# A change to a kernel

A Trainium2 kernel in Tile for eight cores. Each change is traced through the code before it is run; then its result is given, and at the end why.

## The reference

~~~python
import math
import jax, jax.numpy as jnp
from jax import lax
import numpy as np
D_MODEL = 1024
BATCH = 1
SEQ = 256
DEPTH = 2
N_MIXERS = 2
N_CONV_LAYERS = (DEPTH + N_MIXERS - 1) // N_MIXERS
N_ATTN_LAYERS = DEPTH // N_MIXERS
CONV_WIDTH = 3
N_HEADS = 16
N_KV_HEADS = 4
HEAD_DIM = D_MODEL // N_HEADS
GROUP = N_HEADS // N_KV_HEADS
WINDOW = 128
BLOCK = 128
NEG_INF = -1e30
N_BUCKETS = 32
MAX_DISTANCE = 128
PEER_HEADS = 8
N_KEYS = 128
N_EXPERTS = N_KEYS * N_KEYS
PEER_TOPK = 16
QUERY_DIM = 256
SUB_DIM = QUERY_DIM // 2
PEER_CHUNK = 128
RMS_EPS = 1e-6
kernel_name = "hybrid_conv_swa_peer_encoder"
def _rmsnorm(x, g):
    xf = x.astype(jnp.float32)
    y = xf * lax.rsqrt(jnp.mean(xf * xf, axis=-1, keepdims=True) + RMS_EPS)
    return (y * g.astype(jnp.float32)).astype(x.dtype)
def _short_conv_mixer(x, w_in, w_conv, w_out):
    gate_b, gate_c, h = jnp.split(x @ w_in, 3, axis=-1)
    y = lax.conv_general_dilated(
        gate_c * h, w_conv[:, None, :].astype(h.dtype),
        window_strides=(1,), padding=((CONV_WIDTH // 2, CONV_WIDTH // 2),),
        dimension_numbers=("NWC", "WIO", "NWC"), feature_group_count=D_MODEL)
    return (gate_b * y) @ w_out
def _t5_bucket(rel):
    half = N_BUCKETS // 2
    max_exact = half // 2
    ret = jnp.where(rel > 0, half, 0)
    n = jnp.abs(rel)
    nf = jnp.maximum(n, 1).astype(jnp.float32)
    large = max_exact + (jnp.log(nf / max_exact) / math.log(MAX_DISTANCE / max_exact)
                         * (half - max_exact)).astype(jnp.int32)
    large = jnp.minimum(large, half - 1)
    return ret + jnp.where(n < max_exact, n, large)
def _windowed_gqa(x, w_qkv, sink, w_o, rel_bias):
    bsz, s, _ = x.shape
    nb = s // BLOCK
    qkv = x @ w_qkv
    q = qkv[..., :N_HEADS * HEAD_DIM].reshape(bsz, nb, BLOCK, N_KV_HEADS, GROUP, HEAD_DIM)
    k = qkv[..., N_HEADS * HEAD_DIM:(N_HEADS + N_KV_HEADS) * HEAD_DIM].reshape(bsz, s, N_KV_HEADS, HEAD_DIM)
    v = qkv[..., (N_HEADS + N_KV_HEADS) * HEAD_DIM:].reshape(bsz, s, N_KV_HEADS, HEAD_DIM)
    def band(t):
        tp = jnp.pad(t, ((0, 0), (BLOCK, BLOCK), (0, 0), (0, 0)))
        tb = tp.reshape(bsz, nb + 2, BLOCK, N_KV_HEADS, HEAD_DIM)
        return jnp.concatenate([tb[:, :-2], tb[:, 1:-1], tb[:, 2:]], axis=2)
    kw, vw = band(k), band(v)
    scores = jnp.einsum("bnqhgd,bnkhd->bnhgqk", q, kw).astype(jnp.float32) / math.sqrt(HEAD_DIM)
    qi = jnp.arange(BLOCK)[:, None]
    kj = jnp.arange(3 * BLOCK)[None, :]
    rel = kj - BLOCK - qi
    bias = rel_bias[_t5_bucket(rel)].astype(jnp.float32)
    bias = jnp.transpose(bias, (2, 0, 1)).reshape(N_KV_HEADS, GROUP, BLOCK, 3 * BLOCK)
    kpos = jnp.arange(nb)[:, None] * BLOCK - BLOCK + jnp.arange(3 * BLOCK)[None, :]
    valid = (jnp.abs(rel) <= WINDOW)[None] & ((kpos >= 0) & (kpos < s))[:, None, :]
    logits = jnp.where(valid[None, :, None, None], scores + bias, NEG_INF)
    sink_logit = jnp.broadcast_to(sink.astype(jnp.float32).reshape(N_KV_HEADS, GROUP, 1, 1),
                                  logits.shape[:-1] + (1,))
    probs = jax.nn.softmax(jnp.concatenate([logits, sink_logit], axis=-1), axis=-1)[..., :-1]
    out = jnp.einsum("bnhgqk,bnkhd->bnqhgd", probs.astype(vw.dtype), vw)
    return out.reshape(bsz, s, N_HEADS * HEAD_DIM) @ w_o
def _peer(xn, w_q, subkeys, u_tab, v_tab):
    bsz, s, d = xn.shape
    t = xn.reshape(-1, d)
    n_tok = t.shape[0]
    q = (t @ w_q).reshape(n_tok, PEER_HEADS, 2, SUB_DIM)
    sc = jnp.einsum("thpd,hpnd->thpn", q, subkeys).astype(jnp.float32)
    sv, si = lax.top_k(sc, PEER_TOPK)
    cand = (sv[:, :, 0, :, None] + sv[:, :, 1, None, :]).reshape(n_tok, PEER_HEADS, PEER_TOPK * PEER_TOPK)
    cidx = (si[:, :, 0, :, None] * N_KEYS + si[:, :, 1, None, :]).reshape(n_tok, PEER_HEADS, PEER_TOPK * PEER_TOPK)
    top_v, pos = lax.top_k(cand, PEER_TOPK)
    idx = jnp.take_along_axis(cidx, pos, axis=-1)
    g = jax.nn.softmax(top_v, axis=-1)
    n_chunks = n_tok // PEER_CHUNK
    n_sel = PEER_HEADS * PEER_TOPK
    def expert_block(args):
        xc, ic, gc = args
        u = jnp.take(u_tab, ic, axis=0)
        h = jnp.einsum("cd,ced->ce", xc, u)
        a = gc.astype(xc.dtype) * jax.nn.gelu(h, approximate=False)
        return jnp.einsum("ce,ced->cd", a, jnp.take(v_tab, ic, axis=0))
    out = lax.map(expert_block, (t.reshape(n_chunks, PEER_CHUNK, d),
                                 idx.reshape(n_chunks, PEER_CHUNK, n_sel),
                                 g.reshape(n_chunks, PEER_CHUNK, n_sel)))
    return out.reshape(bsz, s, d)
def setup_float32(seed: int = 0) -> dict:
    key = jax.random.key(0)
    ks = jax.random.split(key, 20)
    D = D_MODEL
    nrm = lambda k, shape, scale: jax.random.normal(k, shape, jnp.float32) * scale
    qkv_cols = (N_HEADS + 2 * N_KV_HEADS) * HEAD_DIM
    return {
        "x": nrm(ks[0], (BATCH, SEQ, D), 1.0),
        "conv_norm_g": 1.0 + nrm(ks[1], (N_CONV_LAYERS, D), 0.02),
        "conv_w_in": nrm(ks[2], (N_CONV_LAYERS, D, 3 * D), D ** -0.5),
        "conv_w": nrm(ks[3], (N_CONV_LAYERS, CONV_WIDTH, D), CONV_WIDTH ** -0.5),
        "conv_w_out": nrm(ks[4], (N_CONV_LAYERS, D, D), D ** -0.5),
        "attn_norm_g": 1.0 + nrm(ks[5], (N_ATTN_LAYERS, D), 0.02),
        "attn_w_qkv": nrm(ks[6], (N_ATTN_LAYERS, D, qkv_cols), D ** -0.5),
        "attn_sink": nrm(ks[7], (N_ATTN_LAYERS, N_HEADS), 0.5),
        "attn_w_o": nrm(ks[8], (N_ATTN_LAYERS, N_HEADS * HEAD_DIM, D), (N_HEADS * HEAD_DIM) ** -0.5),
        "rel_bias": nrm(ks[9], (N_BUCKETS, N_HEADS), 0.1),
        "ffn_norm_g": 1.0 + nrm(ks[10], (DEPTH, D), 0.02),
        "peer_w_q": nrm(ks[11], (DEPTH, D, PEER_HEADS * QUERY_DIM), D ** -0.5),
        "peer_subkeys": nrm(ks[12], (DEPTH, PEER_HEADS, 2, N_KEYS, SUB_DIM), SUB_DIM ** -0.5),
        "peer_u": nrm(ks[13], (DEPTH, N_EXPERTS, D), D ** -0.5),
        "peer_v": nrm(ks[14], (DEPTH, N_EXPERTS, D), D ** -0.5),
        "final_norm_g": 1.0 + nrm(ks[15], (D,), 0.02),
    }
def reference_float32(x, conv_norm_g, conv_w_in, conv_w, conv_w_out, attn_norm_g, attn_w_qkv,
              attn_sink, attn_w_o, rel_bias, ffn_norm_g, peer_w_q, peer_subkeys,
              peer_u, peer_v, final_norm_g):
    for i in range(DEPTH):
        j = i // N_MIXERS
        if i % N_MIXERS == 0:
            x = x + _short_conv_mixer(_rmsnorm(x, conv_norm_g[j]), conv_w_in[j], conv_w[j], conv_w_out[j])
        else:
            x = x + _windowed_gqa(_rmsnorm(x, attn_norm_g[j]), attn_w_qkv[j], attn_sink[j],
                                  attn_w_o[j], rel_bias)
        x = x + _peer(_rmsnorm(x, ffn_norm_g[i]), peer_w_q[i], peer_subkeys[i], peer_u[i], peer_v[i])
    return _rmsnorm(x, final_norm_g)
_drawn_inputs = setup_float32
def setup_float32(seed=0):
    import zlib
    import numpy as np
    out = dict(_drawn_inputs(seed))
    spreads = {}
    factors = {'attn_norm_g': 8.0,
     'attn_sink': 8.0,
     'rel_bias': 7.997,
     'ffn_norm_g': 8.0,
     'peer_w_q': 3.693,
     'peer_subkeys': 3.701,
     'peer_u': 4.061,
     'peer_v': 3.651,
     'final_norm_g': 2.877}
    for name, (base, spread) in spreads.items():
        noise = np.random.default_rng([zlib.crc32(name.encode()), seed]).standard_normal(out[name].shape)
        drawn = base * np.exp(spread * noise) if base else spread * noise
        out[name] = __import__('jax').numpy.asarray(drawn.astype(out[name].dtype))
    for name, factor in factors.items():
        out[name] = (out[name] * factor).astype(out[name].dtype)
    return out
def setup_inputs():
    return {k: jnp.asarray(v).astype(jnp.bfloat16) for k, v in setup_float32(0).items()}
def reference(**inputs):
    out = reference_float32(**{k: v.astype(jnp.float32) for k, v in inputs.items()})
    return jax.tree.map(lambda v: v.astype(jnp.bfloat16), out)
~~~

## The kernel

This version passes the check below. Parts that the changes do not touch are left out, as marked.

~~~python
import numpy as np
import ml_dtypes
import concourse.bass as bass
from concourse import mybir
from concourse.kernels.custom_comms import mesh
F32 = mybir.dt.float32
F16 = mybir.dt.float16
BF = mybir.dt.bfloat16
U32 = mybir.dt.uint32
I32 = mybir.dt.int32
A = mybir.AluOpType
AF = mybir.ActivationFunctionType
AX = mybir.AxisListType.X
RG = [list(range(8))]
# ... lines 15 to 22 stand in the diff
def input_shard_spec():
    return {
        "conv_w": (None, None, EIGHT),
        "rel_bias": (None, EIGHT),
        "attn_sink": (None, EIGHT),
        "peer_u": (None, EIGHT, None),
        "peer_v": (None, EIGHT, None),
    }
def bias_onehot():
    t = np.zeros((33, 512), np.float32)
    for u in range(511):
        rel = u - 255
        n = abs(rel)
        if n > 128:
            t[32, u] = -8e30
            continue
        b = max(k for k in range(16) if BUCKET_STARTS[k] <= n)
        t[b + (16 if rel > 0 else 0), u] = 8.0
    return t.astype(ml_dtypes.bfloat16)
def kernel(tc, ins, outs):
    nc = tc.nc
    V, S, P, T = nc.vector, nc.scalar, nc.gpsimd, nc.tensor
    out = outs[0]
    import contextlib
    stack = contextlib.ExitStack()
    with stack:
        cp = stack.enter_context(tc.sbuf_pool(name="const", bufs=1))
        wp = stack.enter_context(tc.sbuf_pool(name="wts", bufs=1))
        ap_ = stack.enter_context(tc.sbuf_pool(name="act", bufs=1))
        sp = stack.enter_context(tc.sbuf_pool(name="small", bufs=1))
        ps = stack.enter_context(tc.psum_pool(name="psum", bufs=2))
        dp = stack.enter_context(tc.tile_pool(name="dram", bufs=1, space=bass.MemoryType.DRAM))
# ... lines 55 to 58 left out
        def order(inst, prev):
            if prev is not None:
                tc.add_manual_dep(inst.ins, prev.ins.name, order_dep, reason="stream order")
            return inst
        def bulk(dst, src, depth=DEPTH):
            d = nc.sync.dma_start(out=dst, in_=src)
            if len(chain) >= depth:
                tc.add_manual_dep(d.ins, chain[-depth].ins.name, sync_dep, reason="bulk load pacing")
            chain.append(d)
        xnat = ap_.tile([128, 2, 1024], BF, name="xnat", tag="gsnd")
        for a in range(2):
            nc.sync.dma_start(out=xnat[:, a, :], in_=ins["x"][0, 128 * a : 128 * a + 128, :])
        grow = cp.tile([43, 128], BF, name="grow")
        gconv = cp.tile([11, 128], BF, name="gconv")
        warm = cp.tile([128, 2], F32, name="warm")
        V.memset(warm[:], 0.0)
        S.activation(warm[:, 1:2], warm[:, 0:1], AF.Gelu)
        nc.scalar.dma_start(out=gconv[0:8, :], in_=ins["conv_norm_g"][0, :].rearrange("(a p) -> a p", p=128))
        nc.scalar.dma_start(out=gconv[8:11, :], in_=ins["conv_w"][0, :, :])
        w_in = wp.tile([128, 8, 3, 128], BF, name="w_in", tag="w_a")
# ... lines 79 to 83 left out
        xown = ap_.tile([32, 1024], BF, name="xown", tag="xa")
        nc.sync.dma_start(out=xown[:], in_=ins["x"][0, bass.ds(pid * 32, 32), :])
# ... lines 86 to 88 left out
        rbx = cp.tile([33, 2], BF, name="rbx")
        V.memset(rbx[:], 1.0)
        nc.sync.dma_start(out=rbx[0:32, :], in_=ins["rel_bias"][:, :])
        ohb = sp.tile([33, 512], BF, name="ohb", tag="scs")
        nc.sync.dma_start(out=ohb[:], in_=nc.inline_tensor(bias_onehot(), name="bias_onehot")[:, :])
        snk = cp.tile([128, 2], BF, name="snk")
        nc.sync.dma_start(out=snk[:], in_=ins["attn_sink"][:, :].to_broadcast([128, 2]))
        io_i = cp.tile([128, 128], I32, name="io_i")
        P.iota(io_i[:], pattern=[[1, 128]], base=0, channel_multiplier=0)
        io_p = cp.tile([128, 1], I32, name="io_p")
        P.iota(io_p[:], pattern=[[0, 1]], base=0, channel_multiplier=1)
# ... lines 100 to 103 left out
        idf = cp.tile([128, 128], F32, name="idf")
        V.tensor_scalar(idf[:], io_f[:], io_pf[:, 0:1], None, A.is_equal)
        io_r = cp.tile([128, 1], F32, name="io_r")
        V.tensor_scalar(io_r[:], io_pf[:], -1.0, 127.0, A.mult, A.add)
        idr = cp.tile([128, 128], BF, name="idr")
        V.tensor_scalar(idr[:], io_f[:], io_r[:, 0:1], None, A.is_equal)
        idb = cp.tile([128, 128], BF, name="idb")
        V.tensor_copy(idb[:], idf[:])
        idh = cp.tile([128, 128], F16, name="idh")
        V.tensor_copy(idh[:], idf[:])
        wz = sp.tile([128, 256], BF, name="wz", tag="sq")
        V.memset(wz[:], 0.0)
        wz_ps = ps.tile([128, 256], F32, name="wz_ps", tag="acc", bufs=4)
        for _ in range(14):
            T.matmul(wz_ps[:], wz[:, 0:128], wz[:], start=True, stop=True)
        ones = cp.tile([128, 128], F32, name="ones")
        V.memset(ones[:], LAM / 1024)
        epst = cp.tile([128, 32], F32, name="epst")
        V.memset(epst[:], 8 * EPS)
        iorep = cp.tile([128, 128, 8], F16, name="iorep")
        io16 = cp.tile([128, 16, 32], F16, name="io16")
        P.tensor_copy(io16[:], io_f[:, 0:16].unsqueeze(2).to_broadcast([128, 16, 32]))
        P.tensor_copy(iorep[:], io_f[:, :].unsqueeze(2).to_broadcast([128, 128, 8]))
        cand = cp.tile([128, 2, 136], F32, name="cand")
        P.memset(cand[:], NEG)
        gall = cp.tile([128, 48], F32, name="gall")
        gps = ps.tile([128, 48], BF, name="gps", tag="mm")
        T.transpose(gps[:, 0:11], gconv[:, :], idb[0:11, 0:11])
# ... lines 132 to 151 stand in the diff
                last = op()
            return last
        xh = ap_.tile([128, 2, 8, 256], F16, name="xh", tag="ah")
        ss = cp.tile([128, 2], F32, name="ss")
        junk = sp.tile([128, 2, 1024], BF, name="junk", tag="eq")
        for a in range(2):
            act_last = S.activation(junk[:, a], xnat[:, a, :], AF.Square, accum_out=ss[:, a : a + 1])
        msA = cp.tile([128, 2], F32, name="msA")
        rsA = cp.tile([128, 2], F32, name="rsA")
        steps = [lambda: V.tensor_scalar(msA[:], ss[:], LAM / 1024, LAM * EPS, A.mult, A.add)] + newton_ops(rsA[:], msA[:], 2)
        phA = ap_.tile([128, 1794], F32, name="phA", tag="grcv")
        RB, cv, gb, yv, RB2, zc = (phA[:, 256 * j : 256 * j + 256] for j in range(6))
        zp = phA[:, 1536:1794]
        gp = {g: ps.tile([128, 256], F32, name=f"gp{g}", tag="acc", bufs=4) for g in (1, 2, 0)}
        pe_last = None
        def conv_mm(k, gs):
            last = pe_last
            for g in gs:
                for hl in range(2):
# ... lines 171 to 178 stand in the diff
                for a in range(2):
                    pe_last = order(T.transpose(tp[:, kk, a * 128 : a * 128 + 128], xnat[:, a, k * 128 : k * 128 + 128], idb[:]), pe_last)
            for kk in range(2):
                k = 2 * j + kk
                if j == 0:
                    dve_last = order(V.tensor_scalar(xh[:, 0, k, :], tp[:, kk, :], g_conv[:, k : k + 1], None, A.mult), dve_last)
                else:
                    act_last = order(S.activation(xh[:, 0, k, :], tp[:, kk, :], AF.Copy, scale=g_conv[:, k : k + 1]), act_last)
            for kk in range(2):
                k = 2 * j + kk
# ... lines 189 to 200 stand in the diff
            if k == 0:
                for a in range(2):
                    m = T.matmul(rb_ps[:, a * 128 : a * 128 + 128], rsA[:, a : a + 1].to_broadcast([128, 128]), idf[:], start=True, stop=True)
                    pe_last = order(m, pe_last)
                V.tensor_copy(RB, rb_ps[:])
                V.tensor_tensor(RB2, RB, RB, A.mult)
                V.memset(zp[:, 0:1], 0.0)
                V.memset(zp[:, 257:258], 0.0)
            pe_last = conv_mm(k, (0,))
# ... lines 210 to 228 stand in the diff
        order(V.tensor_copy(snf[:], snk[:].unsqueeze(2).to_broadcast([128, 2, 2])), dve_last)
        nsnf = cp.tile([128, 2, 2], F32, name="nsnf")
        order(V.tensor_scalar(nsnf[:], snf[:], -1.0, None, A.mult), dve_last)
        def a2a_tok(snd):
            rcv = ap_.tile([128, 8, 64], F16, name="sp_rcv")
# ... lines 234 to 250 stand in the diff
                self.rows = rows
# ... lines 252 to 273 stand in the diff
            def rb(self):
                return self.rstd[:].unsqueeze(1).to_broadcast([128, 8, self.w])
        def split_x(nm, xs, npass):
            h0, nh = nm.t0 // 16, nm.w // 16
            vw = lambda a: a.rearrange("p k (h t) -> p h k t", t=16)
            rb = nm.rstd[:].rearrange("p (h t) -> p h t", t=16).unsqueeze(2).to_broadcast([128, nh, 8, 16])
            xg = vw(nm.xg[:])
            hs = slice(h0, h0 + nh)
            V.tensor_tensor(xs[:, hs, 0], xg, rb, A.mult)
            if npass == 2:
                xn = sp.tile([128, nh, 8, 16], F32, name="xn", tag="xn")
                V.tensor_tensor(xn[:], xg, rb, A.mult)
                return V.tensor_tensor(xs[:, hs, 1], xn[:], xs[:, hs, 0], A.subtract)
        def new_xs(npass):
            return ap_.tile([128, 2, npass, 8, 16], F16, name=f"xs{npass}")
        def new_xa(npass):
            return ap_.tile([128, 2, 8, npass, 8, 16], F16, name="xa", tag="xa")
        def gather_all(xs, npass):
            xr = ap_.tile([128, 8, 2, npass, 8, 16], F16, name="xa", tag="xa")
            mesh.tile_mesh_allgather_device(
                tc, xr[:].rearrange("p r a h k t -> p r (a h k t)"), xs[:].rearrange("p a h k t -> p (a h k t)"), "R p f -> S p R f", replica_groups=RG
            )
            return xr[:].rearrange("p r a h k t -> p a r h k t")
        def gather_x(xs, xa, hf):
            mesh.tile_mesh_allgather_device(
                tc, xa[:, hf].rearrange("p r h k t -> p r (h k t)"), xs[:, hf].rearrange("p h k t -> p (h k t)"), "R p f -> S p R f", replica_groups=RG
            )
        rcv = a2a_tok(snd)
        w_o = wp.tile([128, 8, 1024], BF, name="w_o0", tag="w_o")
        for k in range(8):
            bulk(w_o[:, k, :], ins["conv_w_out"][0, k * 128 : k * 128 + 128, :])
        def load_sk(l):
            skn = wp.tile([128, 2, 8, 128], BF, name="skn", tag="skT")
# ... lines 307 to 310 left out
        def load_wq(l):
            wq = wp.tile([128, 8, 2048], BF, name="wq", tag="wq")
# ... lines 313 to 316 left out
        def prep_sk(skn, prev=None):
            skT = skn[:].rearrange("p a b d -> p (a b) d")
            for a in range(2):
                tp = ps.tile([128, 8, 128], BF, name="tps", tag="tr")
                for b in range(8):
                    order(T.transpose(tp[:, b, :], skn[:, a, b, :], idb[:]), prev)
                S.copy(
                    skT[:, a * 8 : a * 8 + 8, :].rearrange("p m (a b) -> p m a b", b=8),
                    tp[:].rearrange("p b (m a) -> p m a b", m=8),
                )
            return skT
        def new_u():
            return [wp.tile([128, 8, 8, 128], BF, name=f"uT{j}", tag=f"uT{j}") for j in range(2)]
# ... lines 330 to 332 left out
        def prep_u(uT, i0, i1, engines, prev=None):
            last = prev
            for i in range(i0, i1):
                blk = uT[i // 8][:, i % 8]
                tp = ps.tile([128, 8, 128], BF, name="tpu", tag="tr")
                for k in range(8):
                    m = T.transpose(tp[:, k, :], blk[:, k, :], idb[:])
                    if k == 0:
                        order(m, last)
                last = m
                if engines[i % len(engines)] == "a":
                    S.copy(blk, tp[:])
                else:
                    V.tensor_copy(blk, tp[:])
            return last
        def load_v(l, after=None):
            vt = wp.tile([128, 16, 1024], BF, name="vt", tag="vt")
# ... lines 350 to 354 left out
        def peer(xt, xs, xa, l, wts, ublocks, early, gamma_next, done):
            skn, wq, uT, vt = wts
            npass = 2 if l == 0 else 1
            ge = ap_.tile([128, 16, 2, 128], F32 if npass == 2 else F16, name="ge", tag="ge")
            def expert_h(i2):
                prep_u(uT, max(2 * i2, ublocks), 2 * i2 + 2, "a")
                hp = ps.tile([128, 2, 256], F32, name="hp", tag="acc", bufs=4)
                for ii in range(2):
                    i = 2 * i2 + ii
                    for k in range(8):
                        for hl in range(npass):
                            mm = T.matmul(
# ... lines 367 to 371 left out
            for i2 in range(early):
                h_last, _ = expert_h(i2)
            skT = prep_sk(skn, h_last) if l == 0 else skn
            W = 32 * npass
            qp = [ps.tile([128, 8, W], F32, name=f"qp{b}", tag="mm") for b in range(2)]
# ... lines 377 to 425 left out
            po = sp.tile([128, 2, 16], U32, name="pos")
            ra = lambda a0, a1, b0, b1: sv[:, :, 0, a0:a1].unsqueeze(3).to_broadcast([128, 2, a1 - a0, b1 - b0])
            rb_ = lambda a0, a1, b0, b1: sv[:, :, 1, b0:b1].unsqueeze(2).to_broadcast([128, 2, a1 - a0, b1 - b0])
            c8 = cand[:].rearrange("p h (a b) -> p h a b", b=8)
            V.tensor_tensor(c8[:, :, 0:8, :], ra(0, 8, 0, 8), rb_(0, 8, 0, 8), A.add)
            V.tensor_tensor(c8[:, :, 8:16, 0:1], ra(8, 16, 0, 1), rb_(8, 16, 0, 1), A.add)
            V.tensor_tensor(c8[:, :, 16:17, :], ra(0, 1, 8, 16), rb_(0, 1, 8, 16), A.add)
            for hh in range(2):
                cf = cand[:, hh]
                c2 = sp.tile([128, 136], F32, name="c2", tag="xn")
# ... lines 436 to 438 left out
                V.max_index(po[:, hh, 0:8], tv[:, hh, 0:8], cf)
                V.max_index(po[:, hh, 8:16], tv[:, hh, 8:16], c2[:])
            sel = sp.tile([128, 3, 32], F16, name="sel")
            te = sp.tile([128, 2, 16], F32, name="te")
            V.tensor_tensor(te[:], tv[:], tv[:, :, 0:1].to_broadcast([128, 2, 16]), A.subtract)
            ee = sp.tile([128, 2, 16], F32, name="ee")
            S.activation(te[:], te[:], AF.Tanh, scale=0.5)
            V.tensor_scalar(ee[:], te[:], -1.0, 1.0, A.mult, A.add)
            V.reciprocal(ee[:], ee[:])
            V.scalar_tensor_tensor(ee[:], te[:], 1.0, ee[:], A.add, A.mult)
            pa = sp.tile([128, 2, 32], U32, name="pa")
            pv = po[:].rearrange("p a b -> p (a b)")
            V.tensor_scalar(pa[:, 0, :], pv, 3, 15, A.logical_shift_right, A.bitwise_and)
            V.tensor_scalar(pa[:, 1, :], pv, 4, 8, A.logical_shift_right, A.bitwise_and)
            V.scalar_tensor_tensor(pa[:, 1, :], pv, 7, pa[:, 1, :], A.bitwise_and, A.bitwise_or)
            paf = sp.tile([128, 2, 32], F16, name="paf")
            V.tensor_copy(paf[:], pa[:])
            eq = sp.tile([128, 2, 16, 32], F16, name="eq")
            V.tensor_tensor(
                eq[:], paf[:].unsqueeze(2).to_broadcast([128, 2, 16, 32]),
                io16[:].unsqueeze(1).to_broadcast([128, 2, 16, 32]), A.is_equal,
            )
            V.tensor_tensor(eq[:], eq[:], sir[:].rearrange("p q a h k -> p q a (h k)"), A.mult)
            for w in (8, 4, 2):
                V.tensor_tensor(eq[:, :, 0:w], eq[:, :, 0:w], eq[:, :, w : 2 * w], A.add)
            V.tensor_tensor(sel[:, 0:2, :], eq[:, :, 0], eq[:, :, 1], A.add)
            zs = sp.tile([128, 2], F32, name="zs")
            V.tensor_reduce(zs[:], ee[:], AX, A.add)
            rz = sp.tile([128, 2], F32, name="rz")
            V.reciprocal(rz[:], zs[:])
            V.tensor_tensor(sel[:, 2, :].rearrange("p (h k) -> p h k", h=2), ee[:], rz[:].unsqueeze(2).to_broadcast([128, 2, 16]), A.mult)
            selh = sp.tile([128, 3, 32], F16, name="selh")
            V.transpose(selh[:].rearrange("p a b -> p (a b)"), sel[:].rearrange("p a b -> p (a b)"))
            oh = ap_.tile([128, 2, 2, 128, 8], F16, name="oh", tag="ah")
            gsnd = ap_.tile([128, 2, 128, 16], F16, name="gsnd", tag="gsnd")
            grcv = ap_.tile([128, 2, 8, 256], F16, name="grcv", tag="grcv")
            for c in range(4):
                t0, t1 = c * 8, c * 8 + 8
                bc = lambda q: selh[:, q, t0:t1].unsqueeze(1).to_broadcast([128, 128, 8])
                ohi, ohj = oh[:, c % 2, 0], oh[:, c % 2, 1]
                V.tensor_tensor(ohi, iorep[:], bc(0), A.is_equal)
                V.tensor_tensor(ohj, iorep[:], bc(1), A.is_equal)
                V.tensor_tensor(ohi, ohi, bc(2), A.mult)
                for c2_ in range(2):
                    gps_ = ps.tile([128, 4, 128], F32, name="gps_", tag="mm")
                    for tt in range(4):
                        t = 4 * c2_ + tt
                        T.matmul(gps_[:, tt, :], ohj[:, :, t], ohi[:, :, t], start=True, stop=True)
                    tb0 = (t0 + 4 * c2_) % 16
                    S.copy(gsnd[:, c // 2, :, tb0 : tb0 + 4], gps_[:].rearrange("p t i -> p i t"))
                if c % 2 == 1:
                    hf = c // 2
                    mesh.tile_mesh_alltoall_device(
                        tc, grcv[:, hf], gsnd[:, hf].rearrange("p (s i) t -> p s (i t)", s=8), replica_groups=RG
                    )
            for i2 in range(early, 8):
                _, last_gelu = expert_h(i2)
            if l == 0:
                order(S.activation(warm[:, 1:2], warm[:, 0:1], AF.Exp), last_gelu)
            ah = ap_.tile([128, 2, 16, 128], F16, name="ah", tag="ah")
            odt = F32 if npass == 2 else F16
            osn = ap_.tile([128, 2, 2, 512], odt, name="osn", tag="ge")
            orc = ap_.tile([128, 2, 2, 9, 64], odt, name="orc", tag="gsnd")
# ... lines 502 to 508 stand in the diff
                    vw = lambda a: a.rearrange("p i (r t) -> p i r t", t=16)
                    gv = grcv[:, hf].rearrange("p r (i t) -> p i r t", t=16)[:, isl]
                    V.tensor_tensor(vw(ah[:, hf, isl]), vw(ge[:, isl, hf]), gv, A.mult)
            last = None
# ... lines 513 to 532 stand in the diff
                    if hf == 1 and j == 1:
                        last = done(-1, nm0, last)
                    tsl = slice(16 * hf, 16 * hf + 16)
                    V.tensor_reduce(xo[:, g0:g1, tsl], orc[:, hf, j].rearrange("p r (k t) -> p k t r", t=16), AX, A.add)
                    m = nm.feed(j, g0, g1, last if hf == 1 and j == 1 else None)
                nm0, sm0 = nm, m
            return xo, done(1, nm, m)
        uT = new_u()
        load_u(uT, 0, 0, 6)
        wq = load_wq(0)
        skn = load_sk(0)
# ... lines 544 to 550 stand in the diff
        pe_last = nm.feed(1, 4, 8)
        xs_last = split_x(nm, xs, 2)
        xa = gather_all(xs, 2)
        pe_last = prep_u(uT, 4, 6, "a", pe_last)
        tb_ps = ps.tile([2, 512], F32, name="tb_ps", tag="mm")
        order(T.matmul(tb_ps[:], rbx[:], ohb[:], start=True, stop=True), pe_last)
        tb = sp.tile([2, 512], BF, name="tb", tag="eq")
        order(V.tensor_copy(tb[:], tb_ps[:]), xs_last)
        tbd = dp.tile([2, 512], BF, name="tbd")
        nc.sync.dma_start(out=tbd[:, :], in_=tb[:])
        bt = cp.tile([128, 2, 2, 256], BF, name="bt")
        for q in range(2):
            base = tbd[:, :]
            src = bass.AP(base.tensor, base.offset + 128 - 128 * q, [[1, 128], [512, 2], [1, 256]])
            nc.sync.dma_start(out=bt[:, :, q, :], in_=src)
        xs_a = new_xs(2)
        xa_a = [None]
        def after0(hf, nm, last):
            if hf < 0:
                gather_x(xs_a, xa_a[0], 0)
                return prep_u(uT1, 0, 4, "a", last)
            if hf == 0:
                xa_a[0] = new_xa(2)
            split_x(nm, xs_a, 2)
            if hf == 1:
                gather_x(xs_a, xa_a[0], 1)
            return last
        w_a = wp.tile([128, 8, 320], BF, name="w_a", tag="w_a")
# ... lines 579 to 587 left out
        w_o1 = wp.tile([128, 8, 1024], BF, name="w_o1", tag="w_o")
        for k in range(8):
            bulk(w_o1[:, k, :], ins["attn_w_o"][0, k * 128 : k * 128 + 128, :])
        skn1 = load_sk(1)
        wq1 = load_wq(1)
        uT1 = new_u()
        load_u(uT1, 1, 0, 16)
        x2, pe_last = peer(x1, xs, xa, 0, (skn, wq, uT, vt), 6, 3, g_attn, after0)
        xa = xa_a[0]
        qk_ps = ps.tile([128, 2, 256], F32, name="qk_ps", tag="mm")
        vT_ps = ps.tile([64, 256], F32, name="vT_ps", tag="mm")
        qT = ap_.tile([128, 256], F32, name="qT")
        kT = ap_.tile([128, 256], F32, name="kT")
        vT = ap_.tile([64, 256], F16, name="vT")
        nat = lambda a, hf: a.rearrange("p (r h t) -> p h r t", h=2, t=16)[:, hf]
        rt = lambda a: a.rearrange("p (r t) -> p r t", t=16)
        def project(hf, dst, c0, c1, prev=None):
            for k in range(8):
                for hl in range(2):
                    m = T.matmul(dst, w_a[:, k, c0:c1], xa[:, hf, :, hl, k, :], start=(k == 0 and hl == 0), stop=(k == 7 and hl == 1))
                    if k == 0 and hl == 0:
                        order(m, prev)
            return m
        cs = [slice(128 * hf, 128 * hf + 128) for hf in range(2)]
        pe_last = project(0, qk_ps[:, 0, cs[0]], 0, 128, pe_last)
        S.copy(nat(qT[:], 0), rt(qk_ps[:, 0, cs[0]]))
        pe_last = project(0, qk_ps[:, 1, cs[0]], 128, 256, pe_last)
        V.tensor_copy(nat(kT[:], 0), rt(qk_ps[:, 1, cs[0]]))
        pe_last = project(0, vT_ps[:, cs[0]], 256, 320, pe_last)
        V.tensor_copy(nat(vT[:], 0), rt(vT_ps[:, cs[0]]))
        pe_last = prep_u(uT1, 4, 5, "a", pe_last)
        pe_last = project(1, qk_ps[:, 1, cs[1]], 128, 256, pe_last)
        kt_last = V.tensor_copy(nat(kT[:], 1), rt(qk_ps[:, 1, cs[1]]))
        vt1 = load_v(1, kt_last)
        pe_last = project(1, qk_ps[:, 0, cs[1]], 0, 128, pe_last)
        S.copy(nat(qT[:], 1), rt(qk_ps[:, 0, cs[1]]))
        mx = ap_.tile([128, 2, 2], F32, name="mx")
        nmx = ap_.tile([128, 2, 2], F32, name="nmx")
        rsum = ap_.tile([128, 2, 2], F32, name="rsum")
        pe = ap_.tile([128, 2, 2, 256], F16, name="pe", tag="grcv")
        lg = [ps.tile([128, 2, 256], F32, name=f"lg{h}", tag="acc", bufs=4) for h in range(2)]
        for h in range(2):
            for q in range(2):
                T.matmul(lg[h][:, q, :], qT[64 * h : 64 * h + 64, 128 * q : 128 * q + 128], kT[64 * h : 64 * h + 64, :], start=True, stop=False)
                pe_last = T.matmul(lg[h][:, q, :], idr[:], bt[:, h, q, :], start=False, stop=True)
            V.tensor_reduce(mx[:, h, :], lg[h][:], AX, A.max)
            V.scalar_tensor_tensor(nmx[:, h], mx[:, h], -0.125, nsnf[:, h], A.mult, A.min)
            for q in range(2):
                last_exp = S.activation(pe[:, h, q, :], lg[h][:, q, :], AF.Exp, bias=nmx[:, h, q : q + 1], scale=0.125, accum_out=rsum[:, h, q : q + 1])
        project(1, vT_ps[:, cs[1]], 256, 320, pe_last)
        V.tensor_copy(nat(vT[:], 1), rt(vT_ps[:, cs[1]]))
        v_ps = ps.tile([128, 2, 64], F16, name="v_ps", tag="tr")
        for a in range(2):
            T.transpose(v_ps[:, a, :], vT[:, a * 128 : a * 128 + 128], idh[0:64, 0:64])
        vv = ap_.tile([128, 2, 64], F16, name="vv")
        V.tensor_copy(vv[:], v_ps[:])
        es = ap_.tile([128, 2, 2], F32, name="es")
        V.tensor_tensor(es[:], nmx[:], nsnf[:], A.subtract)
        last_exp = order(S.activation(es[:], es[:], AF.Exp), last_exp)
        V.tensor_tensor(rsum[:], rsum[:], es[:], A.add)
        V.reciprocal(rsum[:], rsum[:])
        o_ps = ps.tile([128, 2, 2, 64], F32, name="o_ps", tag="mm")
        for h in range(2):
            pT_ps = ps.tile([128, 2, 256], F16, name="pT_ps", tag="tr")
            for q in range(2):
                for kt in range(2):
                    T.transpose(pT_ps[:, kt, 128 * q : 128 * q + 128], pe[:, h, q, 128 * kt : 128 * kt + 128], idh[:])
            pT = sp.tile([128, 2, 256], F16, name="pT", tag=("xg", "sq")[h])
            if h == 0:
                order(S.activation(warm[:, 1:2], warm[:, 0:1], AF.Gelu), S.copy(pT[:], pT_ps[:]))
            else:
                V.tensor_copy(pT[:], pT_ps[:])
            for q in range(2):
                for kt in range(2):
                    T.matmul(o_ps[:, q, h, :], pT[:, kt, 128 * q : 128 * q + 128], vv[:, kt, :], start=(kt == 0), stop=(kt == 1))
        on = sp.tile([128, 2, 2, 64], F32, name="on", tag="xn")
        os_ = sp.tile([128, 2, 2, 128], F16, name="os_", tag="eq")
        rq = rsum[:].rearrange("p h q -> p q h").unsqueeze(3).to_broadcast([128, 2, 2, 64])
        V.tensor_tensor(os_[:, 0].rearrange("p q (h d) -> p q h d", h=2), o_ps[:], rq, A.mult)
        V.tensor_tensor(on[:], o_ps[:], rq, A.mult)
        V.tensor_tensor(os_[:, 1], on[:].rearrange("p q h d -> p q (h d)"), os_[:, 0], A.subtract)
        oT_ps = ps.tile([128, 2, 256], F16, name="oT_ps", tag="tr")
        for hl in range(2):
            for q in range(2):
                pe_last = T.transpose(oT_ps[:, hl, 128 * q : 128 * q + 128], os_[:, hl, q, :], idh[:])
        snd = ap_.tile([128, 8, 2, 32], F16, name="sp_snd")
        V.tensor_copy(snd[:], oT_ps[:].rearrange("p l (s t) -> p s l t", t=32))
# ... lines 675 to 681 stand in the diff
        pe_last = nm.feed(1, 4, 8)
        split_x(nm, xs1, 1)
        xa1 = gather_all(xs1, 1)
        prep_u(uT1, 8, 10, "a", pe_last)
        yo_t = []
        def after1(hf, nm, last):
            if hf == 0:
# ... lines 689 to 717 stand in the diff
~~~

## The check

Each version is built for the chip and then run in the instruction-level simulator with its race detector on. The run must end, and the outputs must be finite and agree with the reference within bounds. A version can fail by a data race, a semaphore race, a deadlock, NaN or inf, wrong values, a read of memory that it has not written, or a refusal by the build. The simulator fills memory that was never written with NaN and refuses most reads of bytes that still belong to an earlier tile. Tile gives a tile its slot at its first write; tiles of one tag take their slots in the order in which the code first writes them, while other ready work may be reordered; a deadlock over slots is found when the kernel is built.

## Change 1, to the kernel above

~~~diff
--- before.py
+++ after.py
@@ -15,8 +15,7 @@
 EIGHT = ("core_a", "core_b", "hbm")
 EPS = 1e-6
 NEG = -3.0e38
-NC = 0.703952253
-LAM = 4.0 / NC**6
+LAM = 6.285513589630142
 DEPTH = 4
 GROUPS_P = ((0, 4), (4, 8))
 BUCKET_STARTS = [0, 1, 2, 3, 4, 5, 6, 7, 8, 12, 16, 23, 32, 46, 64, 91]
@@ -132,20 +131,17 @@
         dve_last = V.tensor_copy(gall[:, 32:43], gps[:, 0:11])
         g_conv, g_ffn, g_attn, g_fin, cw = gall[:, 32:40], (gall[:, 0:8], gall[:, 8:16]), gall[:, 16:24], gall[:, 24:32], gall[:, 40:43]
         def newton_ops(dst, m, n, np_=128):
-            ii = sp.tile([np_, n], I32, name="nw_i", tag=f"nwi{n}")
             y = sp.tile([np_, n], I32, name="nw_y", tag=f"nwy{n}")
             yf = y[:].bitcast(F32)
+            r = sp.tile([np_, n], F32, name="nw_r", tag=f"nwr{n}")
             t = sp.tile([np_, n], F32, name="nw_t", tag=f"nwt{n}")
-            y1 = sp.tile([np_, n], F32, name="nw_y1", tag=f"nwy1{n}")
             return [
-                lambda: V.tensor_scalar(ii[:].bitcast(U32), m.bitcast(U32), 1, None, A.logical_shift_right),
-                lambda: V.tensor_scalar(y[:], ii[:], -1.0, float(0x5F1FFFF9), A.mult, A.add),
+                lambda: V.tensor_scalar(y[:], m.bitcast(I32), -0.5, -550502400.0, A.mult, A.add),
                 lambda: V.tensor_tensor(t[:], yf, yf, A.mult),
-                lambda: V.tensor_tensor(t[:], t[:], m, A.mult),
-                lambda: V.scalar_tensor_tensor(y1[:], t[:], 2.38924456, yf, A.subtract, A.mult),
-                lambda: V.tensor_tensor(t[:], y1[:], y1[:], A.mult),
-                lambda: V.tensor_tensor(t[:], t[:], m, A.mult),
-                lambda: V.scalar_tensor_tensor(dst, t[:], 3.0 / (NC * NC), y1[:], A.subtract, A.mult),
+                lambda: V.tensor_tensor(r[:], t[:], m, A.mult),
+                lambda: V.scalar_tensor_tensor(t[:], r[:], -3.920372614454078, r[:], A.add, A.mult),
+                lambda: V.scalar_tensor_tensor(t[:], t[:], 6.094919998181696, r[:], A.add, A.mult),
+                lambda: V.scalar_tensor_tensor(dst, t[:], -5.681634946507182, yf, A.add, A.mult),
             ]
         def newton(*a):
             for op in newton_ops(*a):
@@ -171,8 +167,8 @@
                     last = order(T.matmul(gp[g][:], w_in[:, k, g, :], xh[:, hl, k, :], start=(k == 0 and hl == 0), stop=(k == 7 and hl == 1)), last)
             return last
         tps = []
-        for j, tag in enumerate(("tr", "tr", "mm", "tr")):
-            tp = ps.tile([128, 2, 256], BF, name="tp", tag=tag)
+        for j, tag in enumerate(("tr", "tr", "mm", "acc")):
+            tp = ps.tile([128, 2, 256], BF, name="tp", tag=tag, bufs=4 if tag == "acc" else 2)
             tps.append(tp)
             for kk in range(2):
                 k = 2 * j + kk
@@ -189,12 +185,9 @@
                 dve_last = order(V.scalar_tensor_tensor(xh[:, 1, k, :], tp[:, kk, :], g_conv[:, k : k + 1], xh[:, 0, k, :], A.mult, A.subtract), dve_last)
                 if steps:
                     dve_last = order(steps.pop(0)(), dve_last)
-            if j == 2:
-                for k in range(4):
-                    pe_last = conv_mm(k, (1, 2))
         while steps:
             dve_last = order(steps.pop(0)(), dve_last)
-        for k in range(4, 8):
+        for k in range(8):
             pe_last = conv_mm(k, (1, 2))
         rb_ps = ps.tile([128, 256], F32, name="rb_ps", tag="mm")
         for k in range(8):
@@ -210,19 +203,14 @@
         V.tensor_tensor(zc, gp[1][:], RB2, A.mult)
         V.tensor_tensor(zp[:, 1:257], gp[2][:], zc, A.mult)
         V.tensor_scalar(cv, zp[:, 1:257], cw[:, 1:2], None, A.mult)
-        V.tensor_tensor(gb, gp[0][:], RB, A.mult)
         V.scalar_tensor_tensor(cv, zp[:, 0:256], cw[:, 0:1], cv, A.mult, A.add)
         V.scalar_tensor_tensor(cv, zp[:, 2:258], cw[:, 2:3], cv, A.mult, A.add)
-        V.tensor_tensor(yv, gb, cv, A.mult)
+        V.tensor_tensor(cv, cv, RB, A.mult)
+        V.tensor_tensor(yv, gp[0][:], cv, A.mult)
         snd = ap_.tile([128, 8, 2, 32], F16, name="sp_snd")
         yvv = yv.rearrange("p (s t) -> p s t", t=32)
         V.tensor_copy(snd[:, :, 0, :], yvv)
         dve_last = V.tensor_tensor(snd[:, :, 1, :], yvv, snd[:, :, 0, :], A.subtract)
-        x0T = ap_.tile([128, 8, 32], F32, name="x0T", tag="xr", bufs=2)
-        xo_ps = ps.tile([128, 8, 32], BF, name="xo_ps", tag="mm")
-        for k in range(8):
-            order(T.transpose(xo_ps[:, k, :], xown[:, k * 128 : k * 128 + 128], idb[0:32, 0:32]), pe_last)
-        order(V.tensor_copy(x0T[:], xo_ps[:]), dve_last)
         order(T.transpose(gps[:, 16:48], grow[0:32, :], idb[0:32, 0:32]), pe_last)
         order(V.tensor_copy(gall[:, 0:32], gps[:, 16:48]), dve_last)
         snf = cp.tile([128, 2, 2], F32, name="snf")
@@ -234,17 +222,19 @@
             mesh.tile_mesh_alltoall_device(tc, rcv[:], snd[:].rearrange("p s h t -> p s (h t)"), replica_groups=RG)
             return rcv
         def proj_out(rcv, w, resid, name, prev):
-            xt = ap_.tile([128, 8, 32], F32, name=name, tag="xr", bufs=2)
-            for g0, g1 in GROUPS_P:
-                po = ps.tile([128, 4, 64], F32, name="po", tag="mm")
+            xt = ap_.tile([128, 8, 32], F32, name=name, tag="xr")
+            po = [ps.tile([128, 4, 64], F32, name="po", tag="mm") for _ in GROUPS_P]
+            for db in range(8):
+                prev = order(T.matmul(po[db // 4][:, db % 4, :], *resid(db), start=(db % 4 == 0), stop=False), prev)
+            for j, (g0, g1) in enumerate(GROUPS_P):
                 for db in range(g0, g1):
                     for r in range(8):
-                        m = T.matmul(po[:, db - g0, :], w[:, r, db * 128 : db * 128 + 128], rcv[:, r, :], start=(r == 0), stop=(r == 7))
+                        m = T.matmul(po[j][:, db - g0, :], w[:, r, db * 128 : db * 128 + 128], rcv[:, r, :], start=False, stop=(r == 7 and db == g1 - 1))
                         if g0 == 0 and db == 0 and r == 0:
                             order(m, prev)
-                n = g1 - g0
-                V.tensor_tensor(xt[:, g0:g1, :], po[:, 0:n, 0:32], resid[:, g0:g1, :], A.add)
-                V.tensor_tensor(xt[:, g0:g1, :], po[:, 0:n, 32:64], xt[:, g0:g1, :], A.add)
+                lo = sp.tile([128, 4, 32], F32, name="po_lo", tag="xn")
+                S.copy(lo[:], po[j][:, :, 32:64])
+                V.tensor_tensor(xt[:, g0:g1, 0:32], po[j][:, :, 0:32], lo[:], A.add)
             return xt, m
         class Norm:
             def __init__(self, xt, gamma, t0, w, eng=None, rows=False):
@@ -252,22 +242,29 @@
                 self.eng = eng or V
                 self.xt, self.gamma, self.t0, self.w = xt, gamma, t0, w
                 self.sm = ps.tile([128, 32], F32, name="sm_ps", tag="mm")
+                self.out = self.sm[0:32, 0:1] if rows else self.sm[:, 0:w]
                 self.xg = sp.tile([128, 8, w], F32, name="xg", tag="xg")
-                self.sq = sp.tile([128, 8, w], F32, name="sq", tag="sq")
-                self.red = sp.tile([128, 2, w], F32, name="red", tag="red")
-                self.add_stat(epst[:, 0:w], True, False)
+                self.sq = sp.tile([128, 8, 2 * w if rows else w], F32, name="sq", tag="sq")
+                T.matmul(self.out, *((epst[:, 0:32], ones[:, 0:1]) if rows else (ones[:], epst[:, 0:w])), start=True, stop=False)
                 self.rstd = sp.tile([128, w], F32, name="rstd", tag="rstd")
-            def add_stat(self, v, start, stop):
+            def add_stat(self, v, stop):
                 if self.rows:
-                    return T.matmul(self.sm[0 : self.w, 0:1], v, ones[:, 0:1], start=start, stop=stop)
-                return T.matmul(self.sm[:, 0 : self.w], ones[:], v, start=start, stop=stop)
+                    return T.matmul(self.out, v, ones[:, 0:1], start=False, stop=stop)
+                return T.matmul(self.out, ones[:], v, start=False, stop=stop)
             def feed(self, j, g0, g1, prev=None):
                 x = self.xt[:, g0:g1, self.t0 : self.t0 + self.w]
                 w = self.w
-                V.tensor_tensor(self.sq[:, g0:g1], x, x, A.mult)
-                V.tensor_reduce(self.red[:, j, :], self.sq[:, g0:g1].rearrange("p k t -> p t k"), AX, A.add)
-                m = order(self.add_stat(self.red[:, j, :], False, j == 1), prev)
-                self.eng.tensor_tensor(self.xg[:, g0:g1], x, self.gamma[:, g0:g1].unsqueeze(2).to_broadcast([128, g1 - g0, w]), A.mult)
+                xg = self.xg[:, g0:g1]
+                if self.rows:
+                    xx = x.unsqueeze(2).to_broadcast([128, g1 - g0, 2, w])
+                    V.tensor_tensor(self.sq[:, g0:g1].rearrange("p k (a t) -> p k a t", a=2), xx, xx, A.mult)
+                    xg = self.xg[:].rearrange("p (k j) t -> p k j t", j=2)[:, :, j]
+                else:
+                    V.tensor_tensor(self.sq[:, g0:g1], x, x, A.mult)
+                m = prev
+                for db in range(g0, g1):
+                    m = order(self.add_stat(self.sq[:, db], db == 7), m)
+                self.xg_last = self.eng.tensor_tensor(xg, x, self.gamma[:, g0:g1].unsqueeze(2).to_broadcast([128, g1 - g0, w]), A.mult)
                 if j == 1 and not self.rows:
                     newton(self.rstd[:], self.sm[:, 0:w], w)
                 return m
@@ -502,7 +499,9 @@
             for hf in range(2):
                 for j, (g0, g1) in enumerate(GROUPS_P):
                     P.tensor_copy(orc[:, hf, j, 8].rearrange("p (k t) -> p k t", t=16), xt[:, g0:g1, 16 * hf : 16 * hf + 16])
-            xo = ap_.tile([128, 8, 32], F32, name=f"xpeer{l}", tag="xr", bufs=2)
+            xo = ap_.tile([128, 8, 64], F32, name=f"xpeer{l}", tag="xp")
+            if l == 0:
+                P.memset(xo[:, :, 32:64], 0.0)
             for hf in range(2):
                 for i4 in range(4):
                     isl = slice(4 * i4, 4 * i4 + 4)
@@ -513,20 +512,20 @@
             for hf in range(2):
                 nm = Norm(xo, gamma_next, 16 * hf, 16, rows=(l == 1))
                 for j, (g0, g1) in enumerate(GROUPS_P):
-                    vp = ps.tile([128, 4, 128], F32, name="vp", tag="acc", bufs=4)
-                    for db in range(g0, g1):
-                        for i in range(16):
-                            last = mm = T.matmul(vp[:, db - g0, :], vt[:, i, db * 128 : db * 128 + 128], ah[:, hf, i, :], start=(i == 0), stop=(i == 15))
-                            if hf == 1 and db == 4 and i == 0:
-                                order(mm, sm0)
                     piece = osn[:, hf, j].rearrange("p (s k t) -> p s k t", s=8, t=16)
                     rpiece = orc[:, hf, j, 0:8]
-                    src = vp[:].rearrange("p k (s t) -> p s k t", t=16)
-                    if hf == 1 and j == 1:
-                        S.copy(piece[:, 0:4], src[:, 0:4])
-                        V.tensor_copy(piece[:, 4:8], src[:, 4:8])
-                    else:
-                        S.copy(piece, src)
+                    for a0, a1 in ((g0, g1 - 1), (g1 - 1, g1)) if hf == 1 and j == 1 else ((g0, g1),):
+                        vp = ps.tile([128, a1 - a0, 128], F32, name="vp", tag="acc", bufs=4)
+                        for db in range(a0, a1):
+                            for i in range(16):
+                                last = mm = T.matmul(vp[:, db - a0, :], vt[:, i, db * 128 : db * 128 + 128], ah[:, hf, i, :], start=(i == 0), stop=(i == 15))
+                                if hf == 1 and db == 4 and i == 0:
+                                    order(mm, sm0)
+                        src = vp[:].rearrange("p k (s t) -> p s k t", t=16)
+                        if a1 - a0 == 1:
+                            order(V.tensor_copy(piece[:, :, a0 - g0 : a1 - g0], src), nm.xg_last)
+                        else:
+                            S.copy(piece[:, :, a0 - g0 : a1 - g0], src)
                     mesh.tile_mesh_alltoall_device(tc, rpiece, piece.rearrange("p s k t -> p s (k t)"), replica_groups=RG)
                     if hf == 1 and j == 0:
                         done(0, nm0, None)
@@ -544,7 +543,7 @@
         load_u(uT, 0, 6, 16)
         pe_last = prep_u(uT, 0, 4, "a", pe_last)
         vt = load_v(0)
-        x1, pe_last = proj_out(rcv, w_o, x0T, "x1", pe_last)
+        x1, pe_last = proj_out(rcv, w_o, lambda db: (xown[:, db * 128 : db * 128 + 128], idb[0:32, 0:64]), "x1", pe_last)
         xs = new_xs(2)
         nm = Norm(x1, g_ffn[0], 0, 32, P)
         nm.feed(0, 0, 4)
@@ -675,7 +674,7 @@
         rcv = a2a_tok(snd)
         skT1 = prep_sk(skn1)
         pe_last = prep_u(uT1, 5, 8, "av", pe_last)
-        x3, pe_last = proj_out(rcv, w_o1, x2, "x3", pe_last)
+        x3, pe_last = proj_out(rcv, w_o1, lambda db: (idf[:], x2[:, db, :]), "x3", pe_last)
         xs1 = new_xs(1)
         nm = Norm(x3, g_ffn[1], 0, 32, P)
         nm.feed(0, 0, 4)
@@ -689,29 +688,32 @@
                 return last
             if hf < 0:
                 hf = 0
-            rs = sp.tile([16, 1], F32, name="rs")
-            newton(rs[:], nm.sm[0:16, 0:1], 1, 16)
+            rs = sp.tile([32, 1], F32, name="rs")
+            newton(rs[:], nm.sm[0:32, 0:1], 1, 32)
             if hf == 0:
-                yo_t.append(ap_.tile([16, 2, 1024], BF, name="yo", tag="grcv"))
+                yo_t.append(ap_.tile([32, 2, 512], BF, name="yo", tag="grcv"))
             yo = yo_t[0][:, hf]
-            for j in range(2):
-                yo_ps = ps.tile([16, 512], F32, name="yo_ps", tag="tr")
-                for k in range(4):
-                    last = order(T.transpose(yo_ps[:, k * 128 : k * 128 + 128], nm.xg[:, 4 * j + k], idf[:]), last)
-                dst = yo[:, 512 * j : 512 * j + 512]
-                if j == 0:
+            xgv = nm.xg[:].rearrange("p (k j) t -> p k (j t)", j=2)
+            for b in range(2):
+                yo_ps = ps.tile([32, 256], F32, name="yo_ps", tag="tr")
+                for kk in range(2):
+                    last = order(T.transpose(yo_ps[:, kk * 128 : kk * 128 + 128], xgv[:, 2 * b + kk], idf[:]), last)
+                dst = yo[:, 256 * b : 256 * b + 256]
+                if b == 0 or hf == 0:
                     S.activation(dst, yo_ps[:], AF.Copy, scale=rs[:, 0:1])
                 else:
                     V.tensor_scalar(dst, yo_ps[:], rs[:, 0:1], None, A.mult)
             if hf == 1:
-                ya = wp.tile([16, 8, 1024], BF, name="ya0", tag="uT0")
-                yc = wp.tile([16, 8, 1024], BF, name="ya1", tag="uT1")
+                ya = wp.tile([32, 8, 512], BF, name="ya0", tag="uT0")
+                yc = wp.tile([32, 8, 512], BF, name="ya1", tag="uT1")
                 with tc.collective(replica_groups=RG, shared_outs=[ya[:], yc[:]], sems=1) as cc:
                     (recv,) = cc.sems
                     n = cc.remote_dma_broadcast_einops(ya[:], yo_t[0][:, 0], remote_sem=recv, repeat="R p f -> S p R f")
                     n += cc.remote_dma_broadcast_einops(yc[:], yo_t[0][:, 1], remote_sem=recv, repeat="R p f -> S p R f")
                     cc.wait_inc(recv, n, acquire=[ya[:], yc[:]])
+                ov = out[0, :, :].rearrange("(r h t) (j d) -> h j t r d", h=2, t=16, j=2)
                 for h, y in ((0, ya), (1, yc)):
-                    nc.sync.dma_start(out=out[0, :, :].rearrange("(r h t) d -> h t r d", h=2, t=16)[h], in_=y[:])
+                    for j in range(2):
+                        (nc.sync if j == 0 else nc.scalar).dma_start(out=ov[h, j], in_=y[16 * j : 16 * j + 16])
             return last
         peer(x3, xs1, xa1, 1, (skT1, wq1, uT1, vt1), 10, 0, g_fin, after1)
~~~

### Trace

1. The hunks, in order.
 - LAM becomes 6.2855.
 - `newton_ops` gets a negative seed and a cubic, with tags nwy/nwr/nwt.
 - The fourth `tp` moves from tag "tr" to "acc" (bufs=4), and every `conv_mm(k, (1, 2))` moves behind the loop.
 - `gb` is folded into `cv`, and `x0T`/`xo_ps` are removed.
 - `proj_out` adds the residual on TensorE into two live "mm" tiles, with `lo` in tag "xn". Tag "xr" has one slot.
 - `Norm` sums squares through eight matmuls, and its rows form has 32 rows.
 - `xo` is [128, 8, 64] in tag "xp".
 - The last `vp` is split 3+1, and a VectorE copy is ordered after `nm.xg_last`.
 - The final output uses 32 partitions, [32, 8, 512], and four DMAs.

2. Newton values. `m.bitcast(I32), -0.5, -550502400.0` for m = 1: bits 1065353216 give -532676608 - 550502400 = -1083179008 = 0xBF700000, so y = -0.9375. Is a negative seed wrong? r = 0.8789; (r-3.9204)r = -2.673; (that+6.0949)r = 3.008; (3.008-5.6816)·(-0.9375) = 2.507 = sqrt(LAM).
 - For m = 2, y = -0.6875, r = 0.9453, result 1.7728 against 2.50709/1.41421 = 1.7728.
 - For m = 3, y = -0.5625, result 1.4476 against 1.4475.
 - Since m = LAM·(ms+EPS), `dst` is 1/sqrt(ms+EPS), and both negatives cancel in `V.scalar_tensor_tensor(dst, t[:], -5.681634946507182, yf, A.add, A.mult)`.
 - The integer is handled in fp32, as the Trainium skill's Vector page says; at 1e9 the step is 64 to 128, about 1e-5 of a mantissa. `r` survives while `t` is overwritten. Each op has at most one PSUM tensor (`m`).

3. First-norm steps. `steps` now has 7 entries rather than 9. `if steps` and `while steps` drain either count before `rsA` is read at k == 0.

4. "acc" slots. First writes in code order: `wz_ps`, `tp` (j = 3), gp1, gp2, gp0. Does gp0 lack a slot? `wz_ps` has only its 14 matmuls as accessors, so its slot is free by then; `tp` is released after the xh reads. 4 acc + 2 mm + 2 tr = 8 banks, unchanged. The moved `conv_mm` calls still run k = 0..7 with start only at k == 0, hl == 0, and they need `w_in` and `xh`, neither of which depends on them.

5. Conv tail. yv = gp0·(cv·RB) equals the old (gp0·RB)·cv. No printed line reads `gb` any more. `gp[0]` is the only PSUM input of its op.

6. `proj_out` accumulation. po[j] is [128, 4, 64] F32 = 1024 B, one bank each. db 0: start=True clears the bank's bits; db 1..3 start=False, bits clear, so they overwrite; db 4 starts po[1]'s bank; db 5..7 overwrite. Could db 1 run before db 0? `prev = order(...)` chains all eight on TensorE, where PSUM writes land in issue order according to the Trainium skill's PSUM page. The 32 weight matmuls per group use start=False onto set bits, and they overlap the residual's columns, so the tracked write order puts them behind it.
 - First call: lhsT `xown` [32, 128], rhs `idb[0:32, 0:64]` [32, 64]: columns 0..31 get x transposed, 32..63 get zeros.
 - Second call: lhsT `idf`, rhs `x2[:, db, :]` [128, 64]; columns 32..63 come from `P.memset(xo[:, :, 32:64], 0.0)` under l == 0. Those bytes are written before the read.

7. `proj_out` drain. `lo` is 512 B in "xn", whose other tiles reach 1024 B. ScalarE copies columns 32:64, then VectorE reads columns 0:32 with `lo`; the dependency on `lo` keeps the two engines off the bank together. TensorE is finished with po[j] once columns 32:64 of all four db are ready, since each matmul writes all 64 columns.

8. "mm" slots around it. `gps` holds one until the gall copy, `rb_ps` the other until RB. Can po[1] wait for ever? The `gps` transpose follows only conv matmuls and its copy follows `dve_last`; neither needs po. `sm_ps` then follows the release of po[0]. No cycle.

9. Lifetimes. `xown` (tag "xa") is now read by the x1 residual; the next "xa" tile is gathered from xs, which derives from x1. "xr" with one slot: x3 waits for x1, last read by Norm and the `orc[..., 8]` copies of peer 0. "xp": xpeer1 waits for x2, last read by the x3 residual. In layer 1 columns 32:64 of xo are unwritten; `feed` reads only t0..t0+16, and the returned tile is discarded. SBUF gains 1 KiB from "xr" and "xp", less the removed `red` and the fourth newton tag.

10. Norm. Non-rows: ones[128,128]·sq[:, db] for db 0..7 on top of epst: 128·(LAM/1024)·8·EPS = LAM·EPS, the wanted epsilon. Rows: `sq[:, db]` is [128, 32] with tokens duplicated by `a`, giving out [32, 1] with rows 0..15 equal to 16..31. `stop` falls at db == 7. The start matmul is kept ahead by the overlap on `self.out`.

11. New ordering `order(V.tensor_copy(...), nm.xg_last)`. In layer 1 `nm0.xg` (one "xg" slot) is read only in `done(-1, nm0, last)`, coded after this copy. So hf 1's xg write waits for nm0's transposes, and the copy waits for that write. Does it close a ring? The transposes follow `last`, the vp matmul db 7, i 15, which needs `vt`, `ah`, an "acc" slot and, through the db 4 matmul ordered behind it, `sm0` of half 0: vps run hf0j0, hf0j1, hf1j0, hf1j1a, hf1j1b, the fifth taking a slot emptied by a ScalarE copy. The transposes also need "tr" slots, drained by ScalarE with `rs` from nm0.sm, and `yo` in "grcv", free after the `ah` products. None needs the copy or the final all-to-all. The chain is long but acyclic. Across cores, the j = 1 exchange waits for the j = 0 exchange, never the reverse.

12. vp split. [128, 3, 128] = 1536 B and [128, 1, 128] = 512 B, separate banks, so ScalarE and VectorE do not meet. `piece[:, :, 0:3]` and `[:, :, 3:4]` cover the old four.

13. Final transposes. feed(j) stores db = 4j+k at position 2k+j. `xgv[:, k]` is [128, 32] = (j t), transposed to [32, 128] in yo columns 128k. Row 16j+t, column d is D index 512j+d, matching `ov[h, j]` [16, 8, 512] with `y[16*j : 16*j+16]`. The four DMAs write disjoint output; both queues read tracked tiles after `cc.wait_inc`.

14. Weighing. No fault was found. The riskiest access is the copy ordered behind `nm.xg_last` with a single xg slot; it is closed because the transposes that free nm0.xg depend on `last`, a matmul that precedes the copy. Next riskiest is the shared-bank start flag, closed by the `order` chain. Unseen builder rules on 32-partition broadcasts leave some doubt. The forecast is a pass.

Verdict before the run: it passes the check (chance of passing: 77 in 100).

### Result

The version passed the check.

## Why change 1 passed

A near version gave wrong values:

~~~text
AssertionError: relative error 2.386680e-02 > 2e-2
assert 0.023866795436746118 < 0.02
~~~

From that version to this one:

~~~diff
--- before.py
+++ after.py
@@ -16,5 +16,5 @@
 EPS = 1e-6
 NEG = -3.0e38
-LAM = 5.017462593721899
+LAM = 6.285513589630142
 DEPTH = 4
 GROUPS_P = ((0, 4), (4, 8))
@@ -137,9 +137,10 @@
             t = sp.tile([np_, n], F32, name="nw_t", tag=f"nwt{n}")
             return [
-                lambda: V.tensor_scalar(y[:], m.bitcast(I32), -0.5, 1596981248.0, A.mult, A.add),
+                lambda: V.tensor_scalar(y[:], m.bitcast(I32), -0.5, -550502400.0, A.mult, A.add),
                 lambda: V.tensor_tensor(t[:], yf, yf, A.mult),
                 lambda: V.tensor_tensor(r[:], t[:], m, A.mult),
-                lambda: V.scalar_tensor_tensor(t[:], r[:], -3.1110730406498495, r[:], A.add, A.mult),
-                lambda: V.scalar_tensor_tensor(dst, t[:], 4.351145299669926, yf, A.add, A.mult),
+                lambda: V.scalar_tensor_tensor(t[:], r[:], -3.920372614454078, r[:], A.add, A.mult),
+                lambda: V.scalar_tensor_tensor(t[:], t[:], 6.094919998181696, r[:], A.add, A.mult),
+                lambda: V.scalar_tensor_tensor(dst, t[:], -5.681634946507182, yf, A.add, A.mult),
             ]
         def newton(*a):
~~~

The place most likely to break was not synchronisation but the accuracy of the one-pass inverse square root. Both versions seed the same magnitude (0.9375 at m = 1), and from there r = y²·m runs from 0.875 to about 0.99.

The near version closes with a quadratic, `4.351145299669926, yf`. Recounted by hand, at r = 0.875 it gives 2.394581 against 2.394628 (−1.9e-5), and at r = 0.990234 (m = 1.5) it gives 2.251018 against 2.250987 (+1.4e-5).

The passing version inserts `V.scalar_tensor_tensor(t[:], t[:], 6.094919998181696, r[:], A.add, A.mult)`. This cubic gives 2.680193 against 2.680195 and 2.519424 against 2.519425, about 5e-7 and 3e-7. The sign of the seed and LAM only absorb the polynomial's sign and scale.

The near run missed the bound narrowly, 0.0239 against 0.02, and only these lines differ, so the code diff and the message decide. A 2e-5 norm error is far below 2e-2. The likely amplifier is a near-tie in the reference's `lax.top_k`: the norm error changes tokens that the convolution and attention mix, and one swapped expert moves the output. No run printed shows the swap itself.

On a chip. No chip run of this version is shown, and a pass in the simulator leaves that open.

The trace in hindsight. The forecast was right, but step 2 reached it without the accuracy margin. Three points at about four digits cannot separate a 5e-7 fit from one of 2e-5, and the near version shows that the gap matters.

False figures in step 2: "= 3.008" is 3.0074 (3.421756·0.878906), and "result 1.4476 against 1.4475" is 1.44747 on both sides. The conclusion stands.

The counts in steps 3, 9, 10 and 11 hold on recounting: 7 steps against 9, 1 KiB growth from "xr" and "xp", LAM·EPS, five `vp` tiles. The pass settles the doubts about the start flag shared by four `db` slices, the wait on `nm.xg_last`, and the 32-partition broadcast, as far as the checker sees them.

To carry over. When a change shortens an approximation ahead of a top-k selection, evaluate its worst relative error over the whole reduced argument range, to six digits or more. Agreement at a few points to four digits does not show that the selections survive.
